# A change to a kernel

A Trainium2 kernel in raw Bass. Each change is traced through the code before it is run; then its result is given, and at the end why.

## The inputs

From the reference program:

~~~python
D_MODEL = 1024
BATCH = 1
SEQ = 256
DEPTH = 2
GRID_W = 64
CTX_LEN = 256
BRANCH_WIDTH = D_MODEL // 2
N_BRANCH = 3
HEAD_DIM = 64
NA_HEADS = BRANCH_WIDTH // HEAD_DIM
NA_KH_MAX = 8
NA_KW = 16
ROPE_THETA = 10000.0
NEG_INF = -1e30
POOL_WINDOWS = (2, 4, 8, 16)
POOL_GROUPS = len(POOL_WINDOWS)
POOL_GROUP_DIM = BRANCH_WIDTH // POOL_GROUPS
HY_ORDER = 2
HY_SHORT = 3
HY_EMB_DIM = 33
HY_FILTER_HIDDEN = 64
HY_MIN_DECAY = math.log(1e-2) / 0.3
HY_MAX_DECAY = math.log(1e-2) / 1.5
N_EXPERTS = 16
N_GROUPS = 4
EXPERTS_PER_GROUP = N_EXPERTS // N_GROUPS
TOP_K = 2
EXPERT_FF = D_MODEL // 2
N_MOD = 6
RMS_EPS = 1e-6
POOL_OFF = 3 * BRANCH_WIDTH
HY_OFF = POOL_OFF + BRANCH_WIDTH
GATE_OFF = HY_OFF + (HY_ORDER + 1) * BRANCH_WIDTH
IN_WIDTH = GATE_OFF + N_BRANCH * D_MODEL
kernel_name = 'hybrid_natten_pool_hyena_moe_dit'
~~~

The reference program's inputs, by name, type and shape:

~~~text
x: float32 [1, 256, 1024]
c: float32 [1, 1024]
ctx: float32 [1, 256, 1024]
c_ctx: float32 [1024]
norm1_g: float32 [2, 1024]
norm2_g: float32 [2, 1024]
w_mod: float32 [2, 1024, 6144]
b_mod: float32 [2, 6144]
w_in: float32 [2, 1024, 6656]
rpb: float32 [2, 8, 15, 31]
pool_w: float32 [2, 4, 128, 128]
pool_scale: float32 [2, 512]
hy_short_w: float32 [2, 3, 1536]
hy_short_b: float32 [2, 1536]
hy_w1: float32 [2, 33, 64]
hy_b1: float32 [2, 64]
hy_freq: float32 [2, 64]
hy_w2: float32 [2, 64, 64]
hy_b2: float32 [2, 64]
hy_w3: float32 [2, 64, 2048]
hy_skip: float32 [2, 2, 512]
w_branch: float32 [2, 3, 512, 1024]
w_out: float32 [2, 1024, 1024]
w_router: float32 [1024, 16]
router_bias: float32 [16]
w_gate_e: float32 [2, 16, 1024, 512]
w_up_e: float32 [2, 16, 1024, 512]
w_down_e: float32 [2, 16, 512, 1024]
final_g: float32 [1024]
~~~

## The kernel

This version passes the check below. Parts that the changes do not touch are left out, as marked.

~~~python
from contextlib import ExitStack
import concourse.bass as bass
from concourse import mybir
P = 128
D = 1024
DK = D // P
SEQ = 256
CTX = 256
NT = SEQ + CTX
DEPTH = 2
BW = D // 2
BK = BW // P
# ... lines 13 to 16 left out
E_N = 16
# ... lines 18 to 32 left out
AX = mybir.AxisListType
RS = 3
# ... lines 35 to 42 left out
MERGE_C = 18
OUT_C = 4
EXP_C = 6 * E_N
# ... lines 46 to 52 stand in the diff
C_TAP = C_PS + BK
C_SB = C_TAP + NTAP * 12
C_SKIP = C_SB + 12
# ... lines 56 to 64 left out
def build(nc, a, out):
    ctx = ExitStack()
    with ctx:
        def sb(name, shape, dt=F32):
            return ctx.enter_context(nc.sbuf_tensor(name, shape, dt))
        def sem(name):
            return ctx.enter_context(nc.semaphore(name))
        def sems(name, n=DEPTH):
            return [sem(f"{name}{i}") for i in range(n)]
        def both(name):
            return [sem(name)] * DEPTH
# ... lines 76 to 81 left out
        slot_tok = [nc.dram_tensor(f"slot_tok{l}", [E_N * NT, 1], F32).ap() for l in range(DEPTH)]
# ... lines 83 to 88 left out
        dft_f = sb("dft_f", [P, 2, 512])
        dft_i = sb("dft_i", [P, 4, SEQ])
        square = sb("square", [P, 4, P])
        ident, perm, tri, ones = (square[:, i, :] for i in range(4))
        earlier = sb("earlier", [P, 16])
        edge = sb("edge", [P, BK, 16])
        nyq = sb("nyq", [P, 2])
        sel2 = sb("sel2", [P, 2])
# ... lines 97 to 102 stand in the diff
        poolw = sb("poolw", [P, BK, P])
        rbias = sb("rbias", [P, E_N])
        mods = sb("mods", [P, MOD_T, 2])
        gs = sb("gs", [P, 2, DK, 2])
        half_gate = sb("half_gate", [P, DK, 2])
        small = sb("small", [P, 16])
        MIX = 22528
        mix = sb("mix", [P, MIX])
        def area(o, n):
            assert o + n <= MIX
            return mix[:, o:o + n]
# ... lines 114 to 151 left out
        wrt = area(17472, DK * E_N).rearrange("p (k e) -> p k e", k=DK)
# ... lines 153 to 155 left out
        pT_s = area(10240, 3072).rearrange("p (i k t) -> p i k t", i=2, k=6)
        gate_t = work[:, 0:1024].rearrange("p (i t) -> p i t", i=2)
        mtmp = work[:, 1024:1536]
# ... lines 159 to 164 stand in the diff
        didx = sb("didx", [P, 2, 4], U32)
        cnt_u = sb("cnt_u", [P, 1], U32)
        wsel = sb("wsel", [P, 2, 4])
        zero_ids = area(6272, 64)
        hg = area(8192, 2048).rearrange("p (i d) -> p i d", i=2)
# ... lines 170 to 173 left out
        yb = area(15360, 2048).rearrange("p (i d) -> p i d", i=2)
        over_w = [area(0, 4096), area(17408, 4096)]
        over_idx = sb("over_idx", [P, 1], U32)
        xraw = [[area(17408, 2048), area(19456, 2048), area((0, 2048)[l], 2048)] + [ring[:, i] for i in range(RS)]
                for l in range(DEPTH)]
        w_flat = [t[:].rearrange("p a k n -> p (a k n)") for t in (w_hi, w_lo)]
        h_flat = [t[:].rearrange("p k t -> p (k t)") for t in (h_hi, h_lo)]
# ... lines 181 to 186 stand in the diff
        s_ld = sem("constants_loaded")
        s_ldl = sems("layer_params_loaded")
        ring_full = [sem(f"ring_full{i}") for i in range(RS)]
        ring_used = sem("ring_used")
        w_h = sem("weight_half_leading")
        w_l = sem("weight_half_split")
        w_u = sem("weight_half_used")
        h_h = sem("operand_leading")
        h_l = sem("operand_split")
        dve_c = sem("dve_chain")
        act_c = sem("act_chain")
        s_ce = sem("c_exp")
        s_cs = sem("c_silu")
# ... lines 200 to 206 left out
        n_sq = sem("norm_squares")
        n_mm = sem("norm_sums")
        n_a = sem("norm_mean")
        n_s = sem("norm_root")
        n_x = sem("norm_scaled")
        n_h = sem("norm_modulated")
        j_pe = sems("proj_products")
        j_c = sems("conv_centre")
        j_d = sems("proj_taken_dve")
        j_a = sems("proj_taken_act")
        pw_pe = both("pool_products")
        pw_a = both("pool_scaled")
        y_tp = sems("z_transposed")
        y_zt = sems("z_rows_ready")
        y_f = sems("spectrum_ready")
        y_m = sems("spectra_multiplied")
        y_i = sems("inverse_ready")
        y_z = sems("z_updated")
# ... lines 225 to 227 left out
        b_ld = [sems("bias_loaded", 2)] * DEPTH
        b_fix = sems("bias_masked")
        a_sc = sems("scores_ready")
        a_mx = sems("score_max_ready")
        a_ex = sems("exp_ready")
        a_nm = sems("probs_ready")
        a_tr = sems("probs_transposed")
        a_ev = sems("probsT_ready")
        a_pv = sems("attention_out")
        a_o = sems("attention_taken")
        g_pe = sems("merge_products")
        g_t = sems("gate_tanh")
        g_d = sems("merge_taken")
        o_pe = both("out_products")
        o_d = sems("residual_added")
# ... lines 243 to 259 stand in the diff
        x_hd = both("expert_in_dve")
# ... lines 261 to 268 stand in the diff
        x_hid = both("hidden_ready")
# ... lines 270 to 277 stand in the diff
        v_g = sems("over_gathered")
        v_pe = sems("over_products")
        v_mm = sems("over_weights_done")
        v_a = sems("over_tanh")
        v_d = sems("over_vector")
        v_s = sems("over_stored")
        v_done = sems("over_areas_free")
        v_t = sems("over_wait_taken")
        z_g = [sem(f"combine_gathered_tile{j}") for j in range(NT // P)]
# ... lines 287 to 290 left out
        e_t = sem("final_transposed")
        e_c = sem("final_copied")
        e_s = sem("output_stored")
# ... lines 294 to 347 left out
        def gate_up_chunk(l, s, i):
            n = (4, 8)[l]
            return i if s == 0 else n + (s - 1) * (n + n // 2) + i
        def down_chunk(l, s, i):
            n = (4, 8)[l]
            return gate_up_chunk(l, min(s + 1, EXP_C // (n + n // 2) - 1), n) + i if s + 1 < EXP_C // (n + n // 2) \
                else EXP_C - n // 2 + i
# ... lines 355 to 368 left out
        def _(sp):
            for dst, name in ((cc[:, 0, :], "c_cols"), (square[:], "square"), (sel2[:], "sel2"), (par[0][:], "par0"),
                              (xT[:], "x_cols")):
                sp.dma_start(dst, a[name]).then_inc(s_ld, 16)
            def slot_free(at):
                at -= RS
                if at < 0:
                    return
                for l in range(DEPTH):
# ... lines 378 to 384 stand in the diff
                if split_c[at]:
                    sp.wait_ge(w_l, halves_to[at])
                else:
                    sp.wait_ge(ring_used, direct_to[at])
            def expert_load(l, c):
# ... lines 390 to 396 stand in the diff
                    slot = c - (XS - RS)
                    ring_free(max(p for p in range(before_experts[l]) if p % RS == slot))
                elif c < 2 or l:
                    sp.wait_ge(q_lg[l], 2 * l + 1)
                else:
                    sp.wait_ge(t_st[l], 64 * l + 16 * (tcols(l) // P))
                name, e, h = expert_chunks[l][c]
                src = a[name][l, e].rearrange("(p k) n -> p (k n)", p=P)[:, h * 2048:(h + 1) * 2048]
                sp.dma_start(xraw[l][c % XS], src).then_inc(x_full[c % XS], 16)
            def tables(l):
                if l == 0:
                    for dst, name in ((dft_f[:], "dft_f"), (dft_i[:], "dft_i"), (edge[:], "edge"), (earlier[:], "earlier"),
                                      (nyq[:], "nyq"), (slot0[:], "slot0"), (tok_id[:], "tok_id"),
                                      (par[1][:], "par1"), (fin_g[:], "fin_g"), (rbias[:], "router_bias")):
                        sp.dma_start(dst, a[name]).then_inc(s_ldl[l], 16)
                else:
                    sp.wait_ge(z_x[l - 1], 16 * l)
                for dst, src in ((w3s, a["hy_w3"][l]), (decay, a["decay"]), (fz, a["filter_in"]),
                                 (fw1, a["hy_w1"][l]), (fw2, a["hy_w2"][l]),
                                 (poolw[:], a["pool_w"][l].rearrange("g c d -> c g d"))):
                    sp.dma_start(dst, src).then_inc(s_ldl[l], 16)
            for l in range(DEPTH):
                lo = before_experts[l - 1] if l else 0
                for at in range(lo, before_experts[l]):
# ... lines 421 to 433 left out
                    sp.dma_start(rview(at % RS, k), src).then_inc(ring_full[at % RS], 16)
# ... lines 435 to 438 left out
                sp.wait_ge(q_ix[l], l + 1)
                most = sp.value_load(cnt_u[0:1, 0:1], min_val=0, max_val=NT)
                sp.wait_ge(x_hd[l], 16 * l + 1)
                with sp.If(most > CAP[l]):
                    X = CAP[0] // CAP[l]
                    with sp.Fori(0, tcols(l) // CAP[l] - 1) as r:
                        with sp.Fori(0, E_N // X) as q:
# ... lines 446 to 448 left out
                            sp.wait_ge(x_y[l], 16 * l + E_N // X)
                            for x in range(X):
                                sp.wait_ge(v_done[l], b * (2 * X) + (x + 1))
                                for i in range(2):
                                    sp.dma_start(over_w[i].rearrange("p (e n) -> p e n", e=1),
                                                 gu[i][:, bass.ds(q * X + x, 1)]).then_inc(v_w[l], 16)
                            for x in range(X):
                                sp.wait_ge(v_done[l], b * (2 * X) + (X + x + 1))
                                sp.dma_start(over_w[0].rearrange("p (e n) -> p e n", e=1),
                                             dn[:, bass.ds(q * X + x, 1)]).then_inc(v_wd[l], 16)
            sp.wait_ge(e_c, 2)
            sp.dma_start(out[0, 0:P, :], htok[:, 0, :]).then_inc(e_s, 16)
            sp.wait_ge(e_c, 4)
            sp.dma_start(out[0, P:2 * P, :], htok[:, 1, :]).then_inc(e_s, 16)
            sp.wait_ge(e_s, 32)
        @block.gpsimd
        def _(pool):
            for l in range(DEPTH):
                T = tcols(l)
                nt = T // P
                def trail(q, slot, x, raw):
                    pool.wait_ge(w_h, q + 1)
                    pool.tensor_tensor(w_lo[:, slot], rview(raw, 8)[:, :, x * P:(x + 1) * P],
                                       w_hi[:, slot].bitcast(F32), ALU.subtract).then_inc(w_l, 1)
# ... lines 473 to 487 left out
                    for m in range(AHEAD, DK + AHEAD):
                        trail(n * DK + (q0 + m0 + m), m % WS, m % 2, (at_of[("merge", l, 0)] + merge_chunk(m)) % RS)
# ... lines 490 to 523 stand in the diff
                        in_offset=bass.IndirectOffsetOnAxis(ap=e, axis=0)).then_inc(done, 16)
                def store(s):
                    pool.wait_ge(x_ya[l], 16 * l + s + 1)
                    pool.wait_ge(x_yd[l], 16 * l + s + 1)
# ... lines 528 to 548 stand in the diff
                    pool.wait_ge(x_st[l][i], 128 * l + 16 * NS // 2)
                def combine(rows):
                    for j in range(nt):
                        for i in range(2):
                            pool.indirect_dma_start(
# ... lines 554 to 561 stand in the diff
                                           ).then_inc(v_t[l], 1)
                        gather(over_idx[:], hg[:, 0, :], v_g[l])
                        pool.wait_ge(v_d[l], b * 6 + 6)
                        pool.dma_start(y_rows[l][bass.ds(b * P + NS * P, P), :], yb[:, 0, :]).then_inc(v_s[l], 16)
                        pool.wait_ge(v_t[l], b + 1)
                        pool.wait_ge(v_s[l], b * 16 + 16)
                    combine(E_N * T)
# ... lines 569 to 571 left out
        def _(pe):
            mm = nc.tensor.matmul
            tp = nc.tensor.transpose
# ... lines 575 to 609 left out
            for l in range(DEPTH):
                T = tcols(l)
# ... lines 612 to 643 left out
                def filter_part(g):
                    if g == 0:
                        pe.wait_ge(s_ldl[l], 16 * (16 if l == 0 else 6))
                        mm(bank[2][0:HY_H, 0:SEQ], fw1, fz, start=True, stop=True).then_inc(f_p[l], 1)
# ... lines 648 to 844 left out
                def next_mod(g0, g1):
                    if l + 1 < DEPTH:
                        for g in range(g0, g1):
                            mod(l + 1, g)
                next_mod(0, 1)
                nt = T // P
# ... lines 851 to 855 left out
                for j in range(nt):
                    last = tp(bank[6][:, j * E_N:(j + 1) * E_N], logit[:, j * P:(j + 1) * P], ident[0:E_N, 0:E_N])
                last.then_inc(q_lg[l], 1)
                for j in range(nt):
                    if j >= 2:
                        pe.wait_ge(t_ev[l], 8 * l + 2 * (j - 1))
                    for i in range(2):
                        for k in range(4):
# ... lines 864 to 887 stand in the diff
                        pe.wait_ge(x_ha[l], 16 * l + e)
                        pe.wait_ge(x_hd[l], 16 * l + e)
                    for i in range(2):
                        for k in range(4):
                            last = tp(bank[i][:, k * P:(k + 1) * P], hg[:, e % 2, (4 * i + k) * P:(4 * i + k + 1) * P],
                                      ident)
                    last.then_inc(x_tr[l], 1)
# ... lines 895 to 901 stand in the diff
                    pe.wait_ge(x_ha[l], 16 * l + s + 1)
                    pe.wait_ge(x_hd[l], 16 * l + s + 1)
                    for w in range(2):
                        dst = bank[2 + w]
                        for h in range(2):
                            if l == 0:
                                c = gate_up_chunk(l, s, 2 * w + h)
# ... lines 909 to 914 left out
                                last.then_inc(x_u, 1)
                                continue
                            cs = [gate_up_chunk(l, s, 4 * w + 2 * h + x) for x in range(2)]
                            for c in cs:
                                landed(c)
                            for k in range(4):
                                for x, c in enumerate(cs):
# ... lines 922 to 924 left out
                                    if k == 3:
                                        last.then_inc(x_u, 1)
# ... lines 927 to 931 left out
                def down(s):
                    pe.wait_ge(x_hte[l], 32 * l + (2 - l) * (s + 1))
                    if s:
                        pe.wait_ge(x_ya[l], 16 * l + s)
                        pe.wait_ge(x_yd[l], 16 * l + s)
                    for h in range(2):
                        if l == 0:
# ... lines 939 to 946 left out
                            last.then_inc(x_u, 1)
                            continue
                        cs = [down_chunk(l, s, 2 * h + x) for x in range(2)]
                        for c in cs:
                            landed(c)
                        for k in range(2):
                            for o in range(2):
                                for x, c in enumerate(cs):
# ... lines 955 to 957 left out
                                    if k + o == 2:
                                        last.then_inc(x_u, 1)
                    pe.wait_ge(x_u, EXP_C * l + down_chunk(l, s, 2 + 2 * l - 1) + 1)
                    pe.nop().then_inc(x_y[l], 1)
                rows_t(0)
                for s in range(NS + 1):
# ... lines 964 to 969 left out
                    if s < NS:
                        hidden_t(s)
                pe.wait_ge(q_ix[l], l + 1)
                most = pe.value_load(cnt_u[0:1, 0:1], min_val=0, max_val=NT)
# ... lines 974 to 979 stand in the diff
                            for k in range(4):
                                last = tp(bank[i][:, k * P:(k + 1) * P], hg[:, 0, (4 * i + k) * P:(4 * i + k + 1) * P],
                                          ident)
                        last.then_inc(v_pe[l], 1)
                        pe.wait_ge(v_d[l], b * 6 + 2)
                        for x in range(X):
                            cols = slice(x * M, (x + 1) * M)
                            pe.nop().then_inc(v_done[l], 1)
                            pe.wait_ge(v_w[l], b * (32 * X) + (32 * x + 32))
# ... lines 989 to 993 left out
                            pe.wait_ge(v_mm[l], b * (2 * X) + (x + 1))
# ... lines 995 to 1000 left out
                        for x in range(X):
                            cols = slice(x * M, (x + 1) * M)
                            pe.nop().then_inc(v_done[l], 1)
                            pe.wait_ge(v_wd[l], b * (16 * X) + (16 * x + 16))
# ... lines 1005 to 1010 left out
                            pe.wait_ge(v_mm[l], b * (2 * X) + (X + x + 1))
                        pe.nop().then_inc(v_pe[l], 1)
                    pe.wait_ge(v_d[l], (T // CAP[l] - 1) * NS * 6)
                with pe.Else():
                    pe.nop()
                if l + 1 < DEPTH:
                    pe.wait_ge(x_ya[l], 16 * l + NS)
                    pe.wait_ge(x_yd[l], 16 * l + NS)
# ... lines 1019 to 1021 left out
                pe.wait_ge(z_f[l], 4 * l + nt)
                pe.wait_ge(x_ya[l], 16 * l + NS)
                pe.wait_ge(x_yd[l], 16 * l + NS)
# ... lines 1025 to 1037 left out
        def _(act):
            A = nc.scalar.activation
            def norm_act_root(inst, cols, nstream):
# ... lines 1041 to 1043 left out
                for k in range(DK):
                    if k >= 2:
                        act.wait_ge(n_mm, inst * DK + k - 1)
                    A(sqb[:, k % 2, 0:cols], xT[:, k, 0:cols], ACT.Square).then_inc(n_sq, 1)
                act.wait_ge(n_a, inst + 1)
                A(nrm[:, 1, 0:cols], nrm[:, 0, 0:cols], ACT.Sqrt).then_inc(n_s, 1)
            def norm_act_scale(inst, cols, nstream):
                for k in range(DK):
                    act.wait_ge(n_x, inst * DK + k + 1)
                    if inst == 4:
                        A(hT[:, k, 0:cols], hT[:, k, 0:cols], ACT.Identity, scale=fin_g[:, k:k + 1]).then_inc(n_h, 1)
# ... lines 1055 to 1061 left out
                    if w == 0:
                        act.wait_ge(n_h, inst * DK + k + 1)
                        A(h_hi[:, k, :], hT[:, k, :], ACT.Copy).then_inc(h_h, 1)
# ... lines 1065 to 1067 left out
            def mod_rows(l, g):
# ... lines 1069 to 1071 left out
                A(mrow[:, g % 2, :], mbank(l, g)[:, :], ACT.Copy).then_inc(m_ev[l], 1)
# ... lines 1073 to 1089 left out
            A(cc[:, 1, :], cc[:, 0, :], ACT.Exp, scale=-1.0).then_inc(s_ce, 1)
# ... lines 1091 to 1093 left out
            for l in range(DEPTH):
                T = tcols(l)
# ... lines 1096 to 1098 left out
                def lead(q, slot, x, raw, full):
# ... lines 1100 to 1102 left out
                    A(w_hi[:, slot], rview(raw, 8)[:, :, x * P:(x + 1) * P], ACT.Copy).then_inc(w_h, 1)
# ... lines 1104 to 1113 left out
                for g in range(12):
# ... lines 1115 to 1119 left out
                    if g in (0, 2):
                        act.wait_ge(f_d[l], 8 * l + 1 + g // 2)
                        A(fhid[0:HY_H, 1 + g // 2, :], fhid[0:HY_H, 0, :], ACT.Sin).then_inc(f_a[l], 1)
# ... lines 1123 to 1134 left out
                def take_tiles(n):
                    for g in range(done[0], done[0] + n):
# ... lines 1137 to 1143 left out
                        if g < 20:
                            A(qT[:, g - 16, 0:T], b[:, 0:T], ACT.Copy, scale=DH ** -0.5).then_inc(j_a[l], 1)
                        elif g < 24:
                            A(kT[:, g - 20, :], b[:, :], ACT.Copy).then_inc(j_a[l], 1)
                        else:
                            h, j = divmod(g - 24, 4)
                            A(vtok[:, j, h * 256:(h + 1) * 256], b[:, 0:256], ACT.Copy).then_inc(j_a[l], 1)
                    done[0] += n
                for n in range(2 * S):
                    if n:
                        act.wait_ge(y_f[l], 4 * n)
                    for j in range(2):
                        act.wait_ge(y_tp[l], 2 * n + j + 1)
                        A(zt[:, j, :], bank[4 + j][:, :], ACT.Copy).then_inc(y_zt[l], 1)
# ... lines 1158 to 1181 left out
                def attended(h):
                    act.wait_ge(a_pv[l], h + 1)
                    c, p0 = h // 2, (h % 2) * DH
                    A(qT[p0:p0 + DH, c, 0:T], bank[7][p0:p0 + DH, 0:T], ACT.Copy).then_inc(a_o[l], 1)
# ... lines 1186 to 1197 left out
                with act.Fori(0, 3) as n:
                    for m in range(DK):
# ... lines 1200 to 1204 left out
                        A(gate_t[:, m % 2, 0:T], bank[m % 2][:, 0:T], ACT.Tanh, scale=0.5).then_inc(g_t[l], 1)
                act.wait_ge(g_pe[l], 3 * 2 * DK)
                for k in range(DK):
                    act.wait_ge(g_d[l], 2 + 2 * DK + k + 1)
                    A(h_hi[:, k, 0:T], merged[:, k, 0:T], ACT.Copy).then_inc(h_h, 1)
# ... lines 1210 to 1216 left out
                nt = T // P
                act.wait_ge(q_lg[l], 2 * l + 1)
                A(logit[:, 0:T], bank[7][0:E_N, 0:T], ACT.Copy).then_inc(q_ex[l], 1)
                act.wait_ge(q_lg[l], 2 * l + 2)
                A(rt[:, 1, 0:nt * E_N], bank[6][:, 0:nt * E_N], ACT.Exp, scale=-1.0).then_inc(q_ex[l], 1)
# ... lines 1222 to 1228 left out
                def split(c):
                    act.wait_ge(x_full[c % XS], 16 * (c // XS + 1))
                    if c >= XH:
                        act.wait_ge(x_u, c - XH + 1)
                    A(xhi[c % XH], xraw[0][c % XS], ACT.Copy).then_inc(x_wh, 1)
                def splits(cs):
                    if l == 0:
                        for c in cs:
                            split(c)
                def rows_in(e):
# ... lines 1239 to 1243 left out
                    A(heT_hi[:, 0:4, :], bank[0][:, :].rearrange("p (k t) -> p k t", k=4), ACT.Copy).then_inc(x_hh, 1)
                    A(heT_hi[:, 4:8, :], bank[1][:, :].rearrange("p (k t) -> p k t", k=4), ACT.Copy).then_inc(x_ha[l], 1)
                def tanh(s):
                    act.wait_ge(x_u, EXP_C * l + gate_up_chunk(l, s, 2 * l + 1) + 1)
                    A(thb[:, s % 2, :], bank[2][:, :], ACT.Tanh, scale=0.5).then_inc(x_th[l], 1)
                def hid_in(s):
                    act.wait_ge(x_ht[l], 16 * l + s + 1)
                    A(hidT[:, 0, :, :] if l else hidT_hi, bank[4][:, :].rearrange("p (k t) -> p k t", k=4), ACT.Copy
                      ).then_inc(x_hte[l], 1)
                def y_out(s):
                    act.wait_ge(x_y[l], 16 * l + s + 1)
# ... lines 1255 to 1260 stand in the diff
                for s in range(NS + 1):
                    if s < NS:
                        splits([gate_up_chunk(0, s, 3)] + ([down_chunk(0, s - 1, 0)] if s else []))
                        tanh(s)
                        splits([down_chunk(0, s - 1, 1)] if s else [])
                    else:
                        splits([down_chunk(0, s - 1, i) for i in range(2)])
# ... lines 1268 to 1275 left out
                act.wait_ge(q_ix[l], l + 1)
                most = act.value_load(cnt_u[0:1, 0:1], min_val=0, max_val=NT)
                with act.If(most > CAP[l]):
                    with act.Fori(0, (T // CAP[l] - 1) * NS) as b:
                        act.wait_ge(v_pe[l], b * 4 + 2)
                        A(thb[:, 0, :], bank[2][:, :], ACT.Tanh, scale=0.5).then_inc(v_a[l], 1)
# ... lines 1282 to 1284 left out
                for j in range(nt):
                    act.wait_ge(z_g[j], 32 * (l + 1))
                    A(fa[:, j, :], fa[:, j, :], ACT.Copy, scale=wsel[:, 0, j:j + 1]).then_inc(z_s[l], 1)
            norm_act(4, SEQ, 1)
            for j in range(2):
                for i in range(2):
                    act.wait_ge(e_t, 2 * j + i + 1)
                    A(htok[:, j, i * 512:(i + 1) * 512], bank[2 * j + i][:, :], ACT.Copy).then_inc(e_c, 1)
        @block.vector
        def _(dve):
            V = nc.vector
            chain = [0]
            def link(ins, n=1):
                chain[0] += n
                ins.then_inc(dve_c, 1)
                dve.wait_ge(dve_c, chain[0])
# ... lines 1301 to 1349 left out
            for l in range(DEPTH):
                T = tcols(l)
# ... lines 1352 to 1489 left out
                def maxes(h):
# ... lines 1491 to 1495 left out
                    for i, (x, s) in enumerate(units):
# ... lines 1497 to 1507 left out
                        V.tensor_reduce(pstat[:, k, 0:1], b[:, 0:w], AX.X, ALU.max, negate=True).then_inc(a_mx[l], 1)
# ... lines 1509 to 1548 left out
                nt = T // P
                NE = nt * E_N
                G4 = nt * 4
                def r16(i):
                    return rt[:, i, 0:NE]
                def r4(i):
                    return rt[:, i, 0:NE].rearrange("p (g k) -> p g k", k=4)
                def r1(i):
                    return rt[:, i, 0:G4]
                def rje(i):
                    return rt[:, i, 0:NE].rearrange("p (j e) -> p j e", e=E_N)
# ... lines 1560 to 1563 left out
                def place(src, dst, view):
# ... lines 1565 to 1571 left out
                    link(V.tensor_tensor(pairs[1], pairs[1],
                                         earlier[:].rearrange("p (i j) -> p i j", i=4).unsqueeze(1)
                                         .to_broadcast([P, g, 4, 4]), ALU.mult))
                    link(V.tensor_tensor(pairs[0], pairs[0], pairs[1], ALU.add))
                    link(V.tensor_reduce(d, pairs[0], AX.X, ALU.add))
                place(r16(2), r16(3), lambda v: v.rearrange("p (g k) -> p g k", k=4))
                link(V.tensor_scalar(r16(4), r16(3), 1.5, None, ALU.is_lt))
                link(V.tensor_tensor(r16(5), r16(4), r16(2), ALU.mult))
# ... lines 1580 to 1594 stand in the diff
                    link(V.tensor_scalar(rje(18), bank[7][:, 0:NE].rearrange("p (j e) -> p j e", e=E_N),
                                         float(i * CAP[l]), float((E_N - 1) * CAP[l]), ALU.is_ge, ALU.mult))
                    link(V.tensor_tensor(r16(12), r16(12), r16(18), ALU.add))
                link(V.scalar_tensor_tensor(r16(12), r16(12), 1.0, r16(0), ALU.add, ALU.mult))
                link(V.tensor_reduce(rt[:, 13, 0:nt], rje(12), AX.X, ALU.max))
                link(V.tensor_reduce(rt[:, 14, 0:nt], rje(12), AX.X, ALU.add))
                link(V.tensor_tensor(rt[:, 14, 0:nt], rt[:, 14, 0:nt], rt[:, 13, 0:nt], ALU.subtract))
                link(V.tensor_scalar(didx[:, 0, 0:nt], rt[:, 14, 0:nt], -1.0, None, ALU.add))
                link(V.tensor_scalar(didx[:, 1, 0:nt], rt[:, 13, 0:nt], -1.0, None, ALU.add))
                link(V.tensor_reduce(rt[:, 15, 0:1], bank[7][:, 64:64 + E_N], AX.X, ALU.max))
                V.tensor_copy(cnt_u[:], rt[:, 15, 0:1]).then_inc(q_ix[l], 1)
                link(V.tensor_tensor(rje(16), rje(12), rt[:, 13, 0:nt].unsqueeze(2).to_broadcast([P, nt, E_N]),
                                     ALU.is_equal))
                link(V.tensor_tensor(r16(16), r16(16), r16(9), ALU.mult))
                link(V.tensor_reduce(wsel[:, 1, 0:nt], rje(16), AX.X, ALU.add))
                link(V.tensor_reduce(rt[:, 17, 0:nt], rje(9), AX.X, ALU.add))
                link(V.tensor_tensor(wsel[:, 0, 0:nt], rt[:, 17, 0:nt], wsel[:, 1, 0:nt], ALU.subtract))
                def split(c):
# ... lines 1613 to 1626 stand in the diff
                        V.tensor_copy(heT[:, 0, 4:8, :], bank[1][:, :].rearrange("p (k t) -> p k t", k=4)
                                      ).then_inc(x_hd[l], 1)
                        return
                    dve.wait_ge(x_hh, e + 1)
                    V.tensor_tensor(heT_lo[:, 0:4, :], bank[0][:, :].rearrange("p (k t) -> p k t", k=4),
                                    heT_hi[:, 0:4, :].bitcast(F32), ALU.subtract)
                    dve.wait_ge(x_ha[l], e + 1)
                    V.tensor_tensor(heT_lo[:, 4:8, :], bank[1][:, :].rearrange("p (k t) -> p k t", k=4),
                                    heT_hi[:, 4:8, :].bitcast(F32), ALU.subtract).then_inc(x_hd[l], 1)
# ... lines 1636 to 1639 left out
                def hidden(s):
                    dve.wait_ge(x_th2[l], 16 * l + s + 1)
                    dve.wait_ge(x_u, EXP_C * l + gate_up_chunk(l, s, 4 * l + 3) + 1)
# ... lines 1643 to 1645 left out
                def hid_in(s):
                    if l == 0:
                        dve.wait_ge(x_hte[l], 2 * s + 1)
# ... lines 1649 to 1654 stand in the diff
                    V.tensor_copy(yb[:, s % 2, 512:1024], bank[6][:, :]).then_inc(x_yd[l], 1)
                NS = E_N * CAP[l] // P
                splits(range(XH))
                rows_in(0)
                for s in range(NS + 1):
                    if s < NS:
                        splits([gate_up_chunk(0, s, 3)] + ([down_chunk(0, s - 1, 0)] if s else []))
# ... lines 1662 to 1666 left out
                    if s + 1 < NS:
                        splits([gate_up_chunk(0, s + 1, 0)])
                        rows_in(s + 1)
                        splits([gate_up_chunk(0, s + 1, i) for i in (1, 2)])
                    if s:
                        y_out(s - 1)
                    if s < NS:
                        hid_in(s)
                most = dve.value_load(cnt_u[0:1, 0:1], min_val=0, max_val=NT)
# ... lines 1676 to 1681 stand in the diff
                        V.tensor_copy(heT[:, 0, 0:4, :], bank[0][:, :].rearrange("p (k t) -> p k t", k=4))
                        V.tensor_copy(heT[:, 0, 4:8, :], bank[1][:, :].rearrange("p (k t) -> p k t", k=4)
                                      ).then_inc(v_d[l], 1)
# ... lines 1685 to 1696 left out
                        V.tensor_copy(yb[:, 0, 512:1024], bank[6][:, :]).then_inc(v_d[l], 1)
# ... lines 1698 to 1715 left out
def shape_constants():
# ... lines 1717 to 1733 left out
    ident = np.eye(P)
# ... lines 1735 to 1740 left out
    tri = np.triu(np.ones((P, P)), 1)
# ... lines 1742 to 1753 left out
    edge = np.ones((BK, 16))
    for g in range(BK):
        w = 2 << g
        for x in range(16):
            tt = x if x < 8 else n - 16 + x
            edge[g, x] = w / (min(tt + w - w // 2, n) - max(tt - w // 2, 0))
# ... lines 1760 to 1765 stand in the diff
    fr = np.linspace(1e-4, bands - 1, bands, dtype=np.float32)
    an = np.float32(2.0 * np.pi / n) * np.arange(n, dtype=np.float32)
    z = np.concatenate([tl[:, None], np.cos(fr[None, :] * an[:, None]), -np.sin(fr[None, :] * an[:, None])], axis=-1)
# ... lines 1769 to 1815 left out
~~~

## The check

Each version is built for the chip and then run in the instruction-level simulator with its race detector on. The run must end, and the outputs must be finite and agree with the reference within bounds. A version can fail by a data race, a semaphore race, a deadlock, NaN or inf, wrong values, a read of memory that it has not written, or a refusal by the build. The simulator fills memory that was never written with NaN and refuses most reads of bytes that still belong to an earlier tile.

## Change 1, to the kernel above

~~~diff
--- before.py
+++ after.py
@@ -46,7 +46,6 @@
 CAP = [128, 64]
 XS = 6
 XH = 3
-X_DVE = 1536
 HALVES = 2 * (IN_C + 2 * MERGE_C // 3 + OUT_C)
 C_G1, C_G2, C_BMOD = 0, 8, 16
 C_PS = C_BMOD + MOD_T
@@ -97,6 +96,7 @@
         csil = sb("csil", [P, DK, 32])
         slot0 = sb("slot0", [P, DEPTH, E_N])
         tok_id = sb("tok_id", [P, 4])
+        tok_r = sb("tok_r", [P, 4, 2], F32R)
         par = [sb(f"par{l}", [P, C_N]) for l in range(DEPTH)]
         fin_g = sb("fin_g", [P, DK])
         cc = sb("cc", [P, 3, DK * 2])
@@ -159,6 +159,7 @@
         htok = area(0, 4096).rearrange("p (j d) -> p j d", j=4)
         rt = area(4096, 2048).rearrange("p (i x) -> p i x", i=32)
         logit = area(6528, 512)[0:E_N, :]
+        iota = area(5504, 128)
         wide = area(6528, 512).rearrange("p (i x) -> p i x", i=2)
         ids_f = area(6144, 128)[0:64, :]
         tidx = sb("tidx", [P, 64], U32)
@@ -181,6 +182,7 @@
         xhi, xlo = ([w_flat[i][:, 0:2048], w_flat[i][:, 2048:4096], h_flat[i][:, 0:2048]] for i in range(2))
         heT_hi, heT_lo = (h_flat[i][:, 2048:3072].rearrange("p (k t) -> p k t", k=DK) for i in range(2))
         hidT_hi, hidT_lo = (h_flat[i][:, 3072:3584].rearrange("p (k t) -> p k t", k=FK) for i in range(2))
+        one_hot = [h_flat[i][:, 3584:4096].rearrange("p (j r) -> p j r", j=4) for i in range(2)]
         fa = area(0, 4096).rearrange("p (j d) -> p j d", j=4)
         fb = area(8192, 4096).rearrange("p (j d) -> p j d", j=4)
         bank = [ctx.enter_context(nc.psum_tensor(f"bank{i}", [P, 512], F32)) for i in range(8)]
@@ -243,17 +245,16 @@
         t_pe = both("rows_transposed")
         t_ev = both("rows_copied")
         t_st = both("rows_stored")
-        q_z = both("zeros_ready")
-        q_zd = both("slot_table_cleared")
+        q_io = both("iota_loaded")
         q_lg = both("logits_ready")
         q_ex = both("logits_exp")
         q_m = both("experts_chosen")
         q_rk = both("ranks_ready")
         q_ix = both("slots_ready")
-        q_sc = both("slots_scattered")
-        q_tb = both("slot_table_loaded")
-        q_tt = both("slot_table_transposed")
+        q_oh = both("slot_one_hot_ready")
+        q_ot = both("slot_token_ready")
         q_ti = both("token_index_ready")
+        v_tab = sems("over_slot_table")
         x_g = [sems("rows_gathered", 2)] * DEPTH
         x_tr = both("expert_rows_transposed")
         x_ha = both("expert_in_act")
@@ -261,8 +262,7 @@
         x_hh = sem("expert_in_leading")
         x_full = [sem(f"expert_weights_loaded{i}") for i in range(XS)]
         x_wh = sem("expert_weights_leading")
-        x_wd = sem("expert_weights_split_dve")
-        x_wp = sem("expert_weights_split_pool")
+        x_wd = sem("expert_weights_split")
         x_u = sem("expert_weights_used")
         x_th = both("expert_tanh")
         x_th2 = both("gate_silu_ready")
@@ -270,8 +270,8 @@
         x_ht = both("hidden_transposed")
         x_hte = both("hiddenT_ready")
         x_y = both("expert_out_ready")
-        x_ya = both("expert_out_act")
-        x_yd = both("expert_out_dve")
+        x_ya = both("expert_out_first")
+        x_yd = both("expert_out_second")
         x_st = [sems("expert_out_stored", 2)] * DEPTH
         v_w = sems("over_gate_up_loaded")
         v_wd = sems("over_down_loaded")
@@ -378,7 +378,6 @@
                     if at < before_experts[l] <= at + RS:
                         c = EXP_C - RS + (at + RS) % RS
                         sp.wait_ge(x_wd, EXP_C * l + c + 1)
-                        sp.wait_ge(x_wp, EXP_C * l + c + 1)
                         return
                 ring_free(at)
             def ring_free(at):
@@ -390,7 +389,6 @@
                 if c >= XS:
                     if l == 0:
                         sp.wait_ge(x_wd, EXP_C * l + c - XS + 1)
-                        sp.wait_ge(x_wp, EXP_C * l + c - XS + 1)
                     else:
                         sp.wait_ge(x_u, EXP_C * l + c - XS + 1)
                 elif c >= XS - RS:
@@ -490,34 +488,14 @@
                 for m in range(AHEAD, DK):
                     trail(q0 + m0 + 3 * DK + m, m % WS, m % 2, at_of[("out", l, m // 2)] % RS)
                 pool.wait_ge(o_d[l], 8 * streams(l))
-                pool.memset(zero_ids, 0.0).then_inc(q_z[l], 1)
-                pool.wait_ge(q_z[l], l + 1)
-                pool.dma_start(slot_tok[l].rearrange("(p x) o -> p (x o)", p=P), zero_ids).then_inc(q_zd[l], 16)
-                pool.wait_ge(q_zd[l], 16 * (l + 1))
+                pool.dma_start(iota, a["iota"]).then_inc(q_io[l], 16)
                 for j in range(nt):
                     pool.wait_ge(t_ev[l], 8 * l + 2 * (j + 1))
                     pool.dma_start(h_rows[l][j * P:(j + 1) * P, :], htok[:, j, :]).then_inc(t_st[l], 16)
-                pool.wait_ge(q_ix[l], l + 1)
-                for j in range(nt):
-                    for i in range(2):
-                        pool.indirect_dma_start(
-                            out=slot_tok[l], out_offset=bass.IndirectOffsetOnAxis(ap=didx[:, i, j:j + 1], axis=0),
-                            in_=tok_id[:, j:j + 1], in_offset=None).then_inc(q_sc[l], 16)
-                pool.wait_ge(q_sc[l], 16 * 2 * (nt if l == 0 else nt + NT // P))
-                pool.dma_start(ids_f, slot_tok[l].rearrange("(r s) o -> r (s o)", s=P)).then_inc(q_tb[l], 16)
-                def split(c):
-                    pool.wait_ge(x_wh, c + 1)
-                    if c >= XH:
-                        pool.wait_ge(x_u, c - XH + 1)
-                    pool.tensor_tensor(xlo[c % XH][:, X_DVE:2048], xraw[0][c % XS][:, X_DVE:2048],
-                                       xhi[c % XH][:, X_DVE:2048].bitcast(F32), ALU.subtract).then_inc(x_wp, 1)
-                def splits(cs):
-                    if l == 0:
-                        for c in cs:
-                            split(c)
-                splits((0, 1))
-                pool.wait_ge(q_ti[l], l + 1)
                 pool.wait_ge(t_st[l], 64 * l + 16 * nt)
+                def gather_rows(b):
+                    pool.wait_ge(q_ti[l], 16 * l + b + 1)
+                    gather(tidx[:, b:b + 1], hg[:, b % 2, :], x_g[l][b % 2])
                 def gather(e, dst, done):
                     pool.indirect_dma_start(
                         out=dst, out_offset=None, in_=h_rows[l][0:tcols(l), :],
@@ -528,21 +506,15 @@
                     pool.dma_start(y_rows[l][s * P:(s + 1) * P, :], yb[:, s % 2, :]).then_inc(x_st[l][s % 2], 16)
                 NS = E_N * CAP[l] // P
                 for e in range(2):
-                    gather(tidx[:, e:e + 1], hg[:, e, :], x_g[l][e])
-                splits((2,))
+                    gather_rows(e)
                 for s in range(NS + 1):
                     if s < NS:
                         if s == 0:
                             pool.wait_ge(x_tr[l], 16 * l + 1)
-                            gather(tidx[:, 2:3], hg[:, 0, :], x_g[l][0])
-                        splits([gate_up_chunk(0, s, 3)] + ([down_chunk(0, s - 1, 0), down_chunk(0, s - 1, 1)] if s else []))
+                            gather_rows(2)
                         if s + 3 < NS:
                             pool.wait_ge(x_tr[l], 16 * l + s + 2)
-                            gather(tidx[:, s + 3:s + 4], hg[:, (s + 1) % 2, :], x_g[l][(s + 1) % 2])
-                        if s + 1 < NS:
-                            splits([gate_up_chunk(0, s + 1, i) for i in range(3)])
-                    elif l == 0:
-                        splits((down_chunk(0, s - 1, 0), down_chunk(0, s - 1, 1)))
+                            gather_rows(s + 3)
                     if s:
                         store(s - 1)
                 for i in range(2):
@@ -554,8 +526,20 @@
                                 out=(fa if i == 0 else fb)[:, j, :], out_offset=None, in_=y_rows[l][0:rows, :],
                                 in_offset=bass.IndirectOffsetOnAxis(ap=didx[:, i, j:j + 1], axis=0)
                             ).then_inc(z_g[j], 16)
+                pool.wait_ge(q_ix[l], l + 1)
                 most = pool.value_load(cnt_u[0:1, 0:1], min_val=0, max_val=NT)
                 with pool.If(most > CAP[l]):
+                    pool.memset(zero_ids, 0.0).then_inc(v_tab[l], 1)
+                    pool.wait_ge(v_tab[l], 1)
+                    pool.dma_start(slot_tok[l].rearrange("(p x) o -> p (x o)", p=P), zero_ids).then_inc(v_tab[l], 16)
+                    pool.wait_ge(v_tab[l], 17)
+                    for j in range(nt):
+                        for i in range(2):
+                            pool.indirect_dma_start(
+                                out=slot_tok[l], out_offset=bass.IndirectOffsetOnAxis(ap=didx[:, i, j:j + 1], axis=0),
+                                in_=tok_id[:, j:j + 1], in_offset=None).then_inc(v_tab[l], 16)
+                    pool.wait_ge(v_tab[l], 17 + 32 * nt)
+                    pool.dma_start(ids_f, slot_tok[l].rearrange("(r s) o -> r (s o)", s=P)).then_inc(v_tab[l], 16)
                     with pool.Fori(0, (T // CAP[l] - 1) * NS) as b:
                         pool.wait_ge(v_d[l], b * 6 + 1)
                         pool.tensor_tensor(zero_ids[:, 1:2], zero_ids[:, 0:1], zero_ids[:, 0:1], ALU.add
@@ -864,24 +848,30 @@
                             last = tp(bank[2 * (j % 2) + i][:, k * P:(k + 1) * P],
                                       hT[:, 4 * i + k, j * P:(j + 1) * P], ident)
                         last.then_inc(t_pe[l], 1)
+                next_mod(1, 3)
                 pe.wait_ge(q_m[l], l + 1)
                 msk = rt[:, 0, :].rearrange("p (j e) -> p j e", e=E_N)
-                for j in range(nt):
-                    for i in range(j + 1):
-                        mm(bank[7][:, j * E_N:(j + 1) * E_N], tri if i == j else ones, msk[:, i, :],
-                           start=i == 0, stop=i == j)
-                for i in range(nt):
-                    last = mm(bank[7][:, 64:64 + E_N], ones, msk[:, i, :], start=i == 0, stop=i == nt - 1)
-                last.then_inc(q_rk[l], 1)
-                next_mod(1, 4)
-                pe.wait_ge(q_tb[l], 16 * (l + 1))
-                tp(bank[6][:, 64:128], ids_f, ident[0:64, 0:64]).then_inc(q_tt[l], 1)
-                next_mod(4, 5)
+                mm(bank[7][:, 0:nt * E_N], tri, rt[:, 0, 0:nt * E_N], start=True, stop=False)
+                mm(bank[7][:, E_N:2 * E_N], ones, msk[:, 0, :], start=False, stop=nt == 2)
+                if nt == 4:
+                    mm(bank[7][:, 2 * E_N:4 * E_N], ones, rt[:, 20, 0:2 * E_N], start=False, stop=True)
+                mm(bank[7][:, 64:64 + E_N], ones, rt[:, 20, 32:48], start=True, stop=True).then_inc(q_rk[l], 1)
+                NS = E_N * CAP[l] // P
+                M = CAP[l]
+                def slot_tokens(b):
+                    pe.wait_ge(q_oh[l], 16 * l + b + 1)
+                    for j in range(nt):
+                        last = mm(bank[7][:, 128 + 2 * b:130 + 2 * b], one_hot[b % 2][:, j, :], tok_r[:, j, :],
+                                  start=j == 0, stop=j == nt - 1)
+                    last.then_inc(q_ot[l], 1)
+                for b in range(4):
+                    slot_tokens(b)
+                next_mod(3, 5)
+                for b in range(4, NS):
+                    slot_tokens(b)
                 if l + 1 < DEPTH:
                     pe.wait_ge(m_tk[l + 1], MOD_G * (l + 1) + MOD_EARLY)
                 pe.wait_ge(t_ev[l], 8 * l + 2 * nt)
-                NS = E_N * CAP[l] // P
-                M = CAP[l]
                 def rows_t(e):
                     pe.wait_ge(x_g[l][e % 2], 128 * l + 16 * (e // 2 + 1))
                     if e:
@@ -895,7 +885,6 @@
                 def taken(c):
                     pe.wait_ge(x_wh, c + 1)
                     pe.wait_ge(x_wd, c + 1)
-                    pe.wait_ge(x_wp, c + 1)
                 def landed(c):
                     pe.wait_ge(x_full[c % XS], 16 * (EXP_C // XS * l + c // XS + 1))
                 def gate_up(s):
@@ -974,6 +963,8 @@
                 with pe.If(most > CAP[l]):
                     X = CAP[0] // CAP[l]
                     pe.wait_ge(x_y[l], 16 * l + NS)
+                    pe.wait_ge(v_tab[l], 33 + 32 * nt)
+                    tp(bank[6][:, 64:128], ids_f, ident[0:64, 0:64]).then_inc(v_tab[l], 1)
                     with pe.Fori(0, (T // CAP[l] - 1) * NS) as b:
                         pe.wait_ge(v_g[l], b * 16 + 16)
                         for i in range(2):
@@ -1255,6 +1246,8 @@
                     if s >= 2:
                         act.wait_ge(x_st[l][s % 2], 128 * l + 16 * (s // 2))
                     A(yb[:, s % 2, 0:512], bank[5][:, :], ACT.Copy).then_inc(x_ya[l], 1)
+                    if l == 0:
+                        A(yb[:, s % 2, 512:1024], bank[6][:, :], ACT.Copy).then_inc(x_yd[l], 1)
                 NS = E_N * CAP[l] // P
                 splits(range(XH))
                 rows_in(0)
@@ -1580,15 +1573,44 @@
                 link(V.tensor_reduce(r1(6), r4(5), AX.X, ALU.add))
                 place(r1(6), r1(7), lambda v: v.rearrange("p (j g) -> p j g", g=4))
                 link(V.tensor_scalar(r1(8), r1(7), 0.5, None, ALU.is_lt))
-                V.tensor_tensor(r4(0), r4(4), r1(8).unsqueeze(2).to_broadcast([P, G4, 4]), ALU.mult
-                                ).then_inc(q_m[l], 1)
+                link(V.tensor_tensor(r4(0), r4(4), r1(8).unsqueeze(2).to_broadcast([P, G4, 4]), ALU.mult))
+                if nt == 4:
+                    link(V.tensor_tensor(rt[:, 20, 0:16], rt[:, 0, 0:16], rt[:, 0, 16:32], ALU.add))
+                    link(V.tensor_tensor(rt[:, 20, 16:32], rt[:, 20, 0:16], rt[:, 0, 32:48], ALU.add))
+                    V.tensor_tensor(rt[:, 20, 32:48], rt[:, 20, 16:32], rt[:, 0, 48:64], ALU.add).then_inc(q_m[l], 1)
+                else:
+                    V.tensor_tensor(rt[:, 20, 32:48], rt[:, 0, 0:16], rt[:, 0, 16:32], ALU.add).then_inc(q_m[l], 1)
                 dve.wait_ge(q_m[l], l + 1)
+                if l == 0:
+                    link(V.tensor_copy(tok_r[:], tok_id[:].unsqueeze(2).to_broadcast([P, 4, 2])))
                 link(V.tensor_tensor(r16(9), r16(0), r16(1), ALU.mult))
                 link(V.tensor_reduce(rt[:, 10, 0:nt], rje(9), AX.X, ALU.add))
                 link(V.reciprocal(rt[:, 11, 0:nt], rt[:, 10, 0:nt]))
                 link(V.tensor_scalar(rt[:, 11, 0:nt], rt[:, 11, 0:nt], 0.5, None, ALU.mult))
                 link(V.tensor_tensor(rje(9), rje(9), rt[:, 11, 0:nt].unsqueeze(2).to_broadcast([P, nt, E_N]), ALU.mult))
                 dve.wait_ge(q_rk[l], l + 1)
+                NS = E_N * CAP[l] // P
+                X = CAP[0] // CAP[l]
+                link(V.scalar_tensor_tensor(rje(19), bank[7][:, 0:NE].rearrange("p (j e) -> p j e", e=E_N), 1.0, rje(0),
+                                            ALU.add, ALU.mult))
+                dve.wait_ge(q_io[l], 16 * (l + 1))
+                def slot_one_hot(b):
+                    if b >= 2:
+                        dve.wait_ge(q_ot[l], 16 * l + b - 1)
+                    V.tensor_tensor(one_hot[b % 2][:, 0:nt, :].rearrange("p j (x r) -> p j x r", x=X),
+                                    iota[:, 0:CAP[l]].unsqueeze(1).unsqueeze(1).to_broadcast([P, nt, X, CAP[l]]),
+                                    rje(19)[:, :, b * X:(b + 1) * X].unsqueeze(3).to_broadcast([P, nt, X, CAP[l]]),
+                                    ALU.is_equal).then_inc(q_oh[l], 1)
+                def token_index(b, n):
+                    dve.wait_ge(q_ot[l], 16 * l + b + n)
+                    V.tensor_copy(tidx[:, b:b + n],
+                                  bank[7][:, 128 + 2 * b:128 + 2 * (b + n)].rearrange("p (b x) -> p b x", x=2)[:, :, 0]
+                                  ).then_inc(q_ti[l], n)
+                slot_one_hot(0)
+                slot_one_hot(1)
+                token_index(0, 2)
+                slot_one_hot(2)
+                slot_one_hot(3)
                 link(V.tensor_tensor(rje(12), bank[7][:, 0:NE].rearrange("p (j e) -> p j e", e=E_N),
                                      slot0[:, l, :].unsqueeze(1).to_broadcast([P, nt, E_N]), ALU.add))
                 for i in range(1, T // CAP[l]):
@@ -1613,14 +1635,17 @@
                     dve.wait_ge(x_wh, c + 1)
                     if c >= XH:
                         dve.wait_ge(x_u, c - XH + 1)
-                    V.tensor_tensor(xlo[c % XH][:, 0:X_DVE], xraw[0][c % XS][:, 0:X_DVE],
-                                    xhi[c % XH][:, 0:X_DVE].bitcast(F32), ALU.subtract).then_inc(x_wd, 1)
+                    V.tensor_tensor(xlo[c % XH], xraw[0][c % XS], xhi[c % XH].bitcast(F32), ALU.subtract
+                                    ).then_inc(x_wd, 1)
                 def splits(cs):
                     if l == 0:
                         for c in cs:
                             split(c)
-                dve.wait_ge(q_tt[l], l + 1)
-                V.tensor_copy(tidx[:], bank[6][:, 64:128]).then_inc(q_ti[l], 1)
+                token_index(2, 2)
+                for b in range(4, NS, 2):
+                    slot_one_hot(b)
+                    slot_one_hot(b + 1)
+                    token_index(b, 2)
                 def rows_in(e):
                     if l:
                         dve.wait_ge(x_tr[l], 16 * l + e + 1)
@@ -1649,6 +1674,8 @@
                         V.tensor_tensor(hidT_lo, bank[4][:, :].rearrange("p (k t) -> p k t", k=4),
                                         hidT_hi.bitcast(F32), ALU.subtract).then_inc(x_hte[l], 1)
                 def y_out(s):
+                    if l == 0:
+                        return
                     dve.wait_ge(x_y[l], 16 * l + s + 1)
                     if s >= 2:
                         dve.wait_ge(x_st[l][s % 2], 128 * l + 16 * (s // 2))
@@ -1676,6 +1703,8 @@
                 with dve.If(most > CAP[l]):
                     for i in range(2):
                         dve.wait_ge(x_st[l][i], 128 * l + 16 * NS // 2)
+                    dve.wait_ge(v_tab[l], 34 + 32 * nt)
+                    link(V.tensor_copy(tidx[:], bank[6][:, 64:128]))
                     with dve.Fori(0, (T // CAP[l] - 1) * NS) as b:
                         V.tensor_copy(over_idx[:], tidx[:, bass.ds(b + NS, 1)]).then_inc(v_d[l], 1)
                         dve.wait_ge(v_pe[l], b * 4 + 1)
@@ -1760,6 +1789,7 @@
     c["edge"] = np.broadcast_to(edge, (P, BK, 16))
     c["earlier"] = np.broadcast_to(np.tril(np.ones((4, 4)), -1).reshape(16), (P, 16))
     c["slot0"] = np.broadcast_to(np.arange(E_N) * np.array(CAP)[:, None], (P, DEPTH, E_N))
+    c["iota"] = np.broadcast_to(np.arange(1, P + 1), (P, P))
     c["tok_id"] = np.arange(4)[None, :] * P + np.arange(P)[:, None]
     tl = np.linspace(0.0, 1.0, n, dtype=np.float32)
     bands = (HY_E - 1) // 2
~~~

### Trace

**1. Hunks in order.**
- `X_DVE` goes.
- `tok_r` [P,4,2] F32R is new.
- `iota` is `area(5504,128)`. `one_hot[i]` is `h_flat[i][:,3584:4096]`.
- `q_z, q_zd, q_sc, q_tb, q_tt, x_wp` go. `q_io, q_oh, q_ot, v_tab` come.
- SP drops its `x_wp` waits.
- Pool loses its splits and the slot table. It loads iota, gathers per `q_ti`, and builds the table only inside the If.
- PE has new rank matmuls, plus `slot_tokens` into bank 7 columns 128 and up. In the If it transposes into bank 6.
- ACT takes both y halves when l=0.
- DVE gains prefix sums, `tok_r`, row 19, one-hots and `token_index`. It does whole splits and skips `y_out` at l=0.
- The constant `iota` is 1..128.

**2. Rank sums.** `tri` is strictly upper, so the first matmul gives exclusive ranks inside each tile over columns 0:64 (l=0). The second adds `ones`·m0 to columns 16:32. The third adds row 20 columns 0:32, which are m0+m1 and m0+m1+m2, to columns 32:64. With nt=2 only the second is needed. The bits set by the first matmul make the others add. The count matmul at 64:80 has `start=True`, which clears bits but no data. Row 20 columns 32:48 hold the sum of all tiles for both nt. Each prefix add before the last is linked, and the last one increments `q_m`, so PE reads finished bytes. The values are right.

**3. One-hot arithmetic.** Row 19 is (rank+1)·mask. Compared with 1..CAP, an unchosen expert gives 0 and matches nothing. For l=0, X=1, block b is expert b, with 128 rows. For l=1, X=2, CAP=64, block 7 takes experts 14 and 15, NS=8, and column x·64+r equals the old slot number. The matmul over tokens gives the id, or 0 for an empty slot, as the cleared table did. Ids up to 511 are small integers. `tok_r` and `one_hot` are written by DVE under their F32R names; the `tok_r` link and `q_oh` come before PE reads them. The broadcasts have three free dims.

**4. Do iota and one_hot overlap live data?** `rt` rows are 64 wide from 4096, so 5504 is row 22, and iota takes rows 22 and 23. The printed code uses rows 0 to 20. Lines left out might use others; not guessed. `q_io` is waited at 16 and 32. In `h_flat`, 3584 is the end of `hidT_hi`, so nothing overlaps there. PE read the out-projection operand before it issued `q_rk`, and `slot_one_hot(0)` follows DVE's wait on `q_rk`.

**5. Two-slot rotation.** `slot_one_hot(2)` waits `q_ot >= 16l+1`, `slot_one_hot(3)` waits 16l+2, and b=15 waits 16l+14. PE block b waits 16l+b+1. Layer 0 ends both at 16 and layer 1 starts from 16. `token_index(0,2)` waits 2 and adds 2 to `q_ti`, which frees Pool's gathers 0 and 1. The last pair b=14 waits 16. PE supplies blocks 0..3 before `next_mod(3,5)`, so DVE's `token_index(2,2)` has its count. The handshakes close; the inner waits of `mod` are left out.

**6. Who touches bank 7 while PE fills columns 128 and up?** DVE's order after the first pair is:
- `token_index(0, 2)`, which reads bank 7
- `slot_one_hot(2)`, then `slot_one_hot(3)`
- `link(V.tensor_tensor(rje(12), bank[7][:, 0:NE]...` with no wait on `q_ot`
- the `rje(18)` comparisons, each reading `bank[7][:, 0:NE]`
- the reduce of `bank[7][:, 64:64 + E_N]`

PE's order is `slot_tokens(2)` at `q_oh >= 3`, then `slot_tokens(3)` at `q_oh >= 4`.
The first `token_index` is safe: PE cannot start block 2 until `slot_one_hot(2)`, queued later on DVE's FIFO, has completed.
The `rje(12)` read is different. The increment that makes `q_oh` 4 releases four PE writes to `bank[7][:, 134:136]`, and the same completion lets DVE start reading `bank[7][:, 0:64]`. DVE's only waits so far are `q_ot >= 2` in `slot_one_hot(3)` and its own chain. The next wait for PE, `token_index(2, 2)`, comes after all of these reads.

**7. Is that harmless because the columns differ?** For values it is: `start=True` clears bits in the bank and leaves data. For access it is not. The Trainium skill's PSUM page says a TensorE write and a VectorE read in one bank and 32-partition quadrant at once are a collision even at disjoint columns, and must be guarded by bank. Both span all 128 partitions, hence every quadrant. The old kernel had one PE phase in bank 7, closed by `q_rk` before DVE's reads, and put the transposed table in bank 6. The same overlap occurs in layer 1.

**8. Later token_index pairs.** For b=4, DVE issues one-hots 4 and 5, then waits `q_ot` 6 before reading. PE's block 6 needs one-hot 6, queued behind the read. These are ordered.

**9. Overflow table.** `v_tab` runs memset 1, clear 17, scatters 17+32nt, load 33+32nt, PE 34+32nt; every wait is on a full sum. PE's write to bank 6 follows Pool, whose `store(NS-1)` waited `x_ya` and `x_yd`, so ACT's or DVE's bank 6 read is over. The DMA page asks for a dedicated semaphore at 0 on first DMA use, and here it holds 1 after the memset. No printed builder check refuses that, so it remains a smaller doubt.

**10. Splits and y halves.** Each remaining `x_wd` wait covers the whole chunk, since DVE subtracts all 2048 columns. At l=0 ACT increments `x_yd` after its bank 6 copy. PE and Pool wait on it, and PE waits for 16 before layer 1, so DVE's increments do not mix with ACT's. `didx` links all precede `cnt_u` and `q_ix`, which Pool now waits for before the combine.

**11. Weighing.** The arithmetic, the counts traced above and buffer reuse agree. The fault met first would be in layer 0: PE's `slot_tokens(2)` or `slot_tokens(3)` writing bank 7 against DVE's unguarded `rje(12)` read. Nothing orders the pair, and their release points nearly coincide. If the detector looks only at overlapping bytes, the version would get through; by bank it should be reported. Forecast: a PSUM bank conflict on bank 7.

Verdict before the run: it fails with a data race (chance of passing: 40 in 100).

### Result

The version failed with a data race.

~~~text
PsumBankConflict: PSUM bank conflict (core 0): PE WRITE(bank7) and the earlier DVE READ(bank7) both use PSUM bank 7, partitions 0-31, and nothing orders them: the earlier instruction is DVE instruction #500 and engine PE is only synchronized with DVE instructions through #498.
Prior Instruction I-11341 : DVE TensorTensor out=[dt.float32@mix_set+4864:[[22528, 128], [1, 64]]] in=[dt.float32@bank7_set:[[512, 128], [1, 64]], dt.float32@slot0_set:[[32, 128], [0, 4], [1, 16]]] op=AluOpType.add  update:S[dve_chain]++1
Current Instruction I-3713 :  PE Matmult wait:S[slot_one_hot_ready]>=3 out=[dt.float32@bank7_set+132:[[512, 128], [1, 2]]] in=[dt.float32r@tok_r_set:[[8, 128], [1, 2]], dt.float32r@h_hi_set+3584:[[4096, 128], [1, 128]]] start_tensor_calc=True stop_tensor_calc=False tile_size=(128, 128) tile_position=(0, 0) 
~~~

## Why change 1 failed

Another version passed the same check. Against the failing version (the hunks that bear on the fault; one other is left out):

~~~diff
--- before.py
+++ after.py
@@ -860,8 +860,10 @@
                 M = CAP[l]
                 def slot_tokens(b):
                     pe.wait_ge(q_oh[l], 16 * l + b + 1)
+                    if b >= 4:
+                        pe.wait_ge(q_ti[l], 16 * l + b // 2 * 2 - 2)
                     for j in range(nt):
-                        last = mm(bank[7][:, 128 + 2 * b:130 + 2 * b], one_hot[b % 2][:, j, :], tok_r[:, j, :],
+                        last = mm(bank[6 + b // 2 % 2][:, 128 + 2 * b:130 + 2 * b], one_hot[b % 2][:, j, :], tok_r[:, j, :],
                                   start=j == 0, stop=j == nt - 1)
                     last.then_inc(q_ot[l], 1)
                 for b in range(4):
@@ -1591,8 +1593,9 @@
                 dve.wait_ge(q_rk[l], l + 1)
                 NS = E_N * CAP[l] // P
                 X = CAP[0] // CAP[l]
-                link(V.scalar_tensor_tensor(rje(19), bank[7][:, 0:NE].rearrange("p (j e) -> p j e", e=E_N), 1.0, rje(0),
-                                            ALU.add, ALU.mult))
+                ranks = rt[:, 25, 0:NE].rearrange("p (j e) -> p j e", e=E_N)
+                link(V.tensor_copy(rt[:, 25:27, :].rearrange("p i x -> p (i x)")[:, 0:64 + E_N], bank[7][:, 0:64 + E_N]))
+                link(V.scalar_tensor_tensor(rje(19), ranks, 1.0, rje(0), ALU.add, ALU.mult))
                 dve.wait_ge(q_io[l], 16 * (l + 1))
                 def slot_one_hot(b):
                     if b >= 2:
@@ -1604,17 +1607,17 @@
                 def token_index(b, n):
                     dve.wait_ge(q_ot[l], 16 * l + b + n)
                     V.tensor_copy(tidx[:, b:b + n],
-                                  bank[7][:, 128 + 2 * b:128 + 2 * (b + n)].rearrange("p (b x) -> p b x", x=2)[:, :, 0]
+                                  bank[6 + b // 2 % 2][:, 128 + 2 * b:128 + 2 * (b + n)].rearrange("p (b x) -> p b x", x=2)[:, :, 0]
                                   ).then_inc(q_ti[l], n)
                 slot_one_hot(0)
                 slot_one_hot(1)
                 token_index(0, 2)
                 slot_one_hot(2)
                 slot_one_hot(3)
-                link(V.tensor_tensor(rje(12), bank[7][:, 0:NE].rearrange("p (j e) -> p j e", e=E_N),
+                link(V.tensor_tensor(rje(12), ranks,
                                      slot0[:, l, :].unsqueeze(1).to_broadcast([P, nt, E_N]), ALU.add))
                 for i in range(1, T // CAP[l]):
-                    link(V.tensor_scalar(rje(18), bank[7][:, 0:NE].rearrange("p (j e) -> p j e", e=E_N),
+                    link(V.tensor_scalar(rje(18), ranks,
                                          float(i * CAP[l]), float((E_N - 1) * CAP[l]), ALU.is_ge, ALU.mult))
                     link(V.tensor_tensor(r16(12), r16(12), r16(18), ALU.add))
                 link(V.scalar_tensor_tensor(r16(12), r16(12), 1.0, r16(0), ALU.add, ALU.mult))
@@ -1623,7 +1626,7 @@
                 link(V.tensor_tensor(rt[:, 14, 0:nt], rt[:, 14, 0:nt], rt[:, 13, 0:nt], ALU.subtract))
                 link(V.tensor_scalar(didx[:, 0, 0:nt], rt[:, 14, 0:nt], -1.0, None, ALU.add))
                 link(V.tensor_scalar(didx[:, 1, 0:nt], rt[:, 13, 0:nt], -1.0, None, ALU.add))
-                link(V.tensor_reduce(rt[:, 15, 0:1], bank[7][:, 64:64 + E_N], AX.X, ALU.max))
+                link(V.tensor_reduce(rt[:, 15, 0:1], rt[:, 26, 0:E_N], AX.X, ALU.max))
                 V.tensor_copy(cnt_u[:], rt[:, 15, 0:1]).then_inc(q_ix[l], 1)
                 link(V.tensor_tensor(rje(16), rje(12), rt[:, 13, 0:nt].unsqueeze(2).to_broadcast([P, nt, E_N]),
                                      ALU.is_equal))
~~~

The message names DVE #500, `rje(12) = bank[7][:, 0:NE] + slot0`: its output offset 4864 is 4096 + 12·64. Against it stands the PE matmul of `slot_tokens(2)`, at bank 7 offset 132 = 128 + 2·2, waiting only for `slot_one_hot_ready` >= 3.

That wait orders PE after `slot_one_hot(2)`, DVE #498. `slot_one_hot(3)` and the `rje(12)` read come later on DVE. The read waits for no `q_ot` above 2, so neither side is held for the other. The columns are disjoint, but the bank and partitions are shared.

The deciding rule is in the message and on the PSUM skill page: guard by bank and quadrant. There, a TensorE write with a VectorE read collides even at disjoint columns, with error 1004 and mostly wrong read data, so a run on the chip could go wrong when the two overlap.

In the earlier kernel the table transpose wrote bank 6, and `q_rk` closed PE's printed rank writes to bank 7.

The repair copies ranks and counts into `rt` rows 25 and 26 before the one-hots, and all later reads use those. This cures the reported pair. Pairs of blocks alternate between banks 6 and 7, with a `q_ti` wait from b = 4.

The trace in hindsight. The forecast was right, by the right cause; steps 6 and 7 decided it. Step 6 is false where it says "DVE's only waits so far are `q_ot >= 2` in `slot_one_hot(3)` and its own chain": `token_index(0, 2)` also waits for 2, `slot_one_hot(2)` for 1, and `q_rk` and `q_io` come earlier. The race stands.

The result settles step 11's doubt: the detector goes by bank. Step 4 partly rested on left-out lines.

Step 9 passed over `link(V.tensor_copy(tidx[:]...))` inside `dve.If`. Python counts it always, `dve_c` only when taken, so a skipped branch likely leaves later links one short, unless a left-out Else makes it up (not run). The printed hunks of the passing version do not touch that line, and one hunk is left out. The DMA-semaphore doubt did not stop the passing version in the simulator; the doubt stays open, since the branch may have been skipped.

To carry over. When new matmuls go into a PSUM bank that another engine still reads, list every later read of that bank and quadrant, whatever the columns, and find the wait that orders each against each new write.
